# A change to a kernel

A Trainium2 kernel in raw Bass. Each change is traced through the code before it is run; then its result is given, and at the end why.

## The inputs

From the reference program:

~~~python
D_MODEL = 1024
BATCH = 1
SEQ = 512
DEPTH = 1
D_MIX = D_MODEL
D_A = D_MIX // 2
D_B = D_MIX - D_A
N_HEADS_A = 8
HEAD_DIM_A = D_A // N_HEADS_A
N_GROUPS_B = 8
GROUP_DIM_B = D_B // N_GROUPS_B
CHUNK = 128
CONV_WIDTH = 31
D_IN = 2 * D_A + 2 * D_B
D_FF = -(-8 * D_MODEL // (3 * 256)) * 256
N_MOD = 6
EPS = 1e-6
DEPTH_2 = 2
HEAD_DIM = 64
FOX_HEADS = 8
NSA_HEADS = 8
NSA_KV_GROUPS = 2
NSA_GROUP_SIZE = NSA_HEADS // NSA_KV_GROUPS
CMP_BLOCK = 32
CMP_STRIDE = 16
SLC_BLOCK = 64
N_SELECT = 16
WINDOW = 512
Q_BLOCK = 128
POOL_WINDOWS = (2, 4, 8, 16)
POOL_GROUP = D_MODEL // len(POOL_WINDOWS)
FFN_HIDDEN = -(-8 * D_MODEL // (3 * 256)) * 256
RMS_EPS = 1e-6
NEG_INF = -1e30
BIG = 1e30
N_EVEN = (DEPTH_2 + 1) // 2
N_ODD = DEPTH_2 // 2
MIX_WIDTH = (FOX_HEADS + NSA_HEADS) * HEAD_DIM
KV_DIM = NSA_KV_GROUPS * HEAD_DIM
IN_COLS = sum(IN_SIZES)
_drawn_inputs = setup_inputs
def setup_inputs(seed=0):
    out = dict(first_inputs(seed))
    for name, value in second_inputs(seed + 1).items():
        if name != "x":
            out[name + "_2"] = value
    return out
def setup_inputs(seed=0):
    import zlib
    import numpy as np
    out = dict(_drawn_inputs(seed))
    spreads = {}
    factors = {'b_in': 4.644, 'a_ln_g': 4.483, 'a_ln_b': 8.0, 'b_conv_b': 4.27, 'b_gn_b': 6.684}
    for name, (base, spread) in spreads.items():
        noise = np.random.default_rng([zlib.crc32(name.encode()), seed]).standard_normal(out[name].shape)
        drawn = base * np.exp(spread * noise) if base else spread * noise
        out[name] = __import__('jax').numpy.asarray(drawn.astype(out[name].dtype))
    for name, factor in factors.items():
        out[name] = (out[name] * factor).astype(out[name].dtype)
    return out
~~~

## The kernel

This version passes the check below. Parts that the changes do not touch are left out, as marked.

~~~python
from contextlib import ExitStack
import numpy as np
import concourse.bass as bass
from concourse import mybir
F32 = mybir.dt.float32
F32R = mybir.dt.float32r
ALU = mybir.AluOpType
ACT = mybir.ActivationFunctionType
P = 128
S = 512
D = 1024
C = D // P
TC = S // P
DA = D // 2
CA = DA // P
# ... lines 16 to 28 left out
_SIZES = [("c", 8), ("ada_b", 64), ("norm1", 8), ("norm2", 8), ("normf", 8), ("b_in", 16), ("gn_g", 4),
          ("gn_b", 4), ("conv_b", 4), ("conv_w", 4 * TAPS), ("on_a", 4), ("on_b", 4), ("norm_g2", 64),
          ("pool_s", 8)]
COL = {}
_at = 0
for _n, _w in _SIZES:
    COL[_n] = _at
    _at += _w
NVEC = _at
ADA_N = 8
ADA_A = 2 * C
ADA_B = (ADA_N - 2) * C
# ... lines 41 to 50 left out
def build_program(nc, xT, vec, ada_w, w_in, w_out, ffi, ffo, ln_rows, ws, bs, att_w, att_out, bf, pe, w1, w2,
                  pool_w, f2i, f2o, outT):
    ctx = ExitStack()
    with ctx:
# ... lines 55 to 66 left out
        VEC = sb("vec_sb", [P, NVEC])
        MOD = sb("mod", [P, 64])
        GS = sb("gs", [P, 3, C])
        PG = sb("pool_gs", [P, C])
        CACT = sb("c_act", [P, C])
# ... lines 72 to 78 left out
        PS = [ctx.enter_context(nc.psum_tensor(f"bank{i}", [P, S], F32)) for i in range(8)]
        NS, RB = PS[6], PS[7]
        with ExitStack() as life:
            def lb(name, shape, dt=F32):
                return life.enter_context(nc.sbuf_tensor(name, shape, dt))
            U = lb("u_act", [P, CA, S])
            V = lb("v_act", [P, CA, S])
            Y = lb("y_pad", [P, CA, S + TAPS - 1])
            SIG = lb("sig", [P, S])
            CV = lb("conv", [P, CA, S])
# ... lines 89 to 91 left out
            BS = lb("bs_sb", [P, CA, P])
# ... lines 93 to 95 left out
            SELG = lb("selg", [GB, CA, P])
# ... lines 97 to 99 left out
            AAC = lb("ada_acc", [P, ADA_N, D])
            AWB = lb("ada_w", [P, 4, D])
# ... lines 102 to 156 left out
        ev = [sem(f"bank{i}_evacuated") for i in range(2)]
        raw_used = sem("raw_block_used")
        ld_ada = [sem(f"ada_block_loaded{i}") for i in range(4)]
        ada_used = sem("ada_block_added")
        ada_mul = sem("ada_block_multiplied")
        ada_sum = sem("ada_vector_summed")
        ld_x, ld_vec, ld_ln, ld_ws, ld_bs, ld_att = (sem(n) for n in (
            "x_loaded", "vec_loaded", "ln_loaded", "ws_loaded", "bs_loaded", "att_const_loaded"))
        const_ready, pool_chain, c_ready, mod_ready = (sem(n) for n in (
            "const_ready", "pool_chain", "c_ready", "mod_ready"))
# ... lines 167 to 185 left out
        kinds = (("n1", C, 1, C - 1, C, C, C), ("na", CA, 1, CA - 1, CA, CA, CA), ("nb", CA, 1, CA - 1, CA, CA, CA),
# ... lines 187 to 194 left out
        def split_hi(n, par, s, kc, rnd, first=False):
# ... lines 196 to 198 left out
            nc.scalar.activation(WH[par][:, 0:kc * P], RAW[s][:, 0:kc * P], ACT.Copy).then_inc(whi, 1)
# ... lines 200 to 234 left out
        def block(n, par, kc, hi, lo, k0, bank, start, stop, ready=None, between=None):
# ... lines 236 to 269 left out
        def dve_diag(nj_, width):
            nc.vector.wait_ge(n_used, nj_.used + 1)
            nc.vector.tensor_scalar(STAT[:, 0:4], NS[:, 0:4], 1.0 / width, EPS, ALU.mult, ALU.add).then_inc(n_ms, 1)
            nc.vector.wait_ge(n_rs, nj_.count)
            nc.vector.tensor_tensor(DG.rearrange("p (i t) -> p i t", i=TC),
                                    IDN[:, :].rearrange("p (i t) -> p i t", i=1).to_broadcast([P, TC, P]),
                                    STAT[:, 4:8].rearrange("p (i t) -> p i t", t=1).to_broadcast([P, TC, P]),
                                    ALU.mult).then_inc(n_dg, 1)
# ... lines 278 to 280 left out
        def sq_p1(k):
            return (U if k < CA else V)[:, k % CA, :]
# ... lines 283 to 288 left out
        def pool_sum(nj_, K, sq):
            nc.gpsimd.wait_ge(n_sq, nj_.sq + 1)
            for k in range(1, K):
# ... lines 292 to 294 left out
                nc.gpsimd.tensor_tensor(ACC, sq(k), sq(0) if k == 1 else ACC, ALU.add).then_inc(n_acc, 1)
        def act_parts(nj_, K, k0=0, shift=None):
            for k in range(K):
                nc.scalar.wait_ge(n_t, nj_.t + k + 1)
                if shift is None:
                    nc.scalar.activation(HH[:, k0 + k, :], TMP[:, k % 2, :], ACT.Copy).then_inc(n_hi, 1)
# ... lines 301 to 303 left out
        def dve_parts(nj_, K, src, gain, k0=0, shift=None):
            nc.vector.wait_ge(n_rb, nj_.count)
            def low(k):
# ... lines 307 to 310 left out
                else:
                    nc.vector.scalar_tensor_tensor(HL[:, k0 + k, :], TMP[:, k % 2, :], shift(k), hi, ALU.add,
                                                   ALU.subtract).then_inc(n_lo, 1)
            for k in range(K):
                if k >= 2:
                    nc.vector.wait_ge(n_lo, nj_.lo + k - 1)
                nc.vector.scalar_tensor_tensor(TMP[:, k % 2, :], src(k), gain(k), RB[:, :], ALU.mult,
                                               ALU.mult).then_inc(n_t, 1)
# ... lines 319 to 321 left out
        def vcol(name, k):
            return VEC[:, COL[name] + k:COL[name] + k + 1]
        def dve_clear_acc(nj_):
            nc.vector.memset(ACC, 0.0).then_inc(n_acc, 1)
        def dve_gated(nj_, name, m, b, gate0):
            cnt = O0[name] // 2
            nc.vector.wait_ge(mm, m[1])
            nc.vector.scalar_tensor_tensor(X[:, bass.ds(m[0], 1), :], PS[b][:, :].rearrange("p (a s) -> p a s", a=1),
                                           MOD[:, bass.ds(gate0 + m[0], 1)], X[:, bass.ds(m[0], 1), :],
                                           ALU.mult, ALU.add).then_inc(ev[b], 1)
            nc.vector.wait_ge(n_sq, nj_.sq + m[0] + 1)
            nc.vector.wait_ge(n_acc, nj_.acc + m[0] + 1)
            nc.vector.tensor_tensor(ACC, ACC, TMP[:, b, :], ALU.add).then_inc(n_acc, 1)
# ... lines 335 to 337 left out
        def act_m(nj_, name, m, b, done, gain, sqscale=None):
            nc.scalar.wait_ge(mm, done)
            nc.scalar.activation(M[:, bass.ds(m, 1), :], PS[b][:, :].rearrange("p (a s) -> p a s", a=1), ACT.Copy,
                                 scale=gain)
# ... lines 342 to 344 left out
            else:
                nc.scalar.activation(TMP[:, b, :], PS[b][:, :], ACT.Square, scale=sqscale).then_inc(ev[b], 1)
        def dve_m(nj_, name, m, b, half):
            nc.vector.wait_ge(ev[b], O0[name] // 2 + half + 1)
            nc.vector.wait_ge(n_acc, nj_.acc + m + 1)
            nc.vector.tensor_tensor(ACC, ACC, TMP[:, b, :], ALU.add).then_inc(n_acc, 1)
        def dve_add_normed(nj_, xs):
            nc.vector.wait_ge(n_rb, nj_.count)
            def add(k):
                nc.vector.wait_ge(n_t, nj_.t + k + 1)
                nc.vector.tensor_tensor(X[:, k, :], X[:, k, :], TMP[:, k % 2, :], ALU.add).then_inc(xs, 1)
            for k in range(C):
                if k >= 2:
                    nc.vector.wait_ge(xs, k - 1)
                nc.vector.tensor_tensor(TMP[:, k % 2, :], M[:, k, :], RB[:, :], ALU.mult).then_inc(n_t, 1)
                if k >= 1:
                    add(k - 1)
            add(C - 1)
        ff = [{k: sem(f"ffn{j}_{k}") for k in ("hid_hi", "hid_lo")} for j in range(3)]
        xs = [sem(f"x_renewed{j}") for j in range(5)]
        def act_ffi(name, s, g, t):
# ... lines 366 to 369 left out
            else:
                nc.scalar.wait_ge(ev[1], o + 1)
                nc.scalar.activation(FH[:, bass.ds(j, 1), :], TMP2[:, t // 2:t // 2 + 1, :],
                                     ACT.Copy).then_inc(s["hid_hi"], 1)
        def dve_ffi(name, s, g, t):
            j, o = 2 * g + t // 2, O0[name] // 2 + 2 * g + t // 2
            if t % 2 == 1:
# ... lines 377 to 379 left out
                nc.vector.tensor_tensor(TMP2[:, t // 2, :], TMP[:, t // 2, :], PS[1][:, :],
                                        ALU.mult).then_inc(ev[1], 1)
# ... lines 382 to 384 left out
        j1 = {k: sem("p1_" + k) for k in (
            "vt", "vtc", "bn", "bna", "msv", "rsv", "ln1", "ln", "conv", "gm", "xc", "sq", "var", "v32", "sd", "rc",
            "r8t", "r8", "gb", "gx", "yb", "sp", "ya1", "ya")}
# ... lines 388 to 404 left out
        def _(sp):
            sp.dma_start(VEC[:, :], vec).then_inc(ld_vec, 16)
# ... lines 407 to 413 left out
            with sp.Fori(1, 4) as r:
                for s in range(4):
                    sp.wait_ge(raw_used, 4 * (r - 1) + s + 1)
                    load(s, ada_block(4 * r + s), D)
            def load_ada(i, src):
                sp.dma_start(AWB[:, i % 4, :], src).then_inc(ld_ada[i % 4], 16)
            for s in range(4):
                sp.wait_ge(raw_used, ADA_A - 3 + s)
                load(s, w_in[s], D)
                load_ada(s, ada_w[ADA_A + s])
            with sp.Fori(0, 3) as q:
                for t in range(4):
                    sp.wait_ge(wlo, 4 * q + t + 1)
                    load(t, w_in[bass.ds(4 * q + t + 4, 1), :, :].rearrange("a p n -> (a p) n"), D)
                    for i in range(3 * t, 3 * t + 3):
                        sp.wait_ge(ada_used, 12 * q + i + 1)
                        load_ada(i, ada_block(12 * q + i + ADA_A + 4))
            for t in range(4):
                sp.wait_ge(wlo, 13 + t)
                load(t, w_out[t], C * P)
                for i in range(40 + 3 * t, min(43 + 3 * t, ADA_B)):
                    sp.wait_ge(ada_used, i - 3)
# ... lines 436 to 457 left out
            for s in range(4):
                sp.wait_ge(raw_used, ADA_A + s + 1)
# ... lines 460 to 467 left out
        def _(pool):
# ... lines 469 to 485 left out
            chain(pool.affine_select(out=sg, in_=sg, compare_op=ALU.not_equal, fill=1.0, base=0,
                                     pattern=[[-2, CA], [-1, 2], [0, 64]], channel_multiplier=1))
# ... lines 488 to 494 left out
            with pool.Fori(0, ADA_N - 2) as j:
                acc = AAC[:, bass.ds(2 + j, 1), :].rearrange("p a n -> p (a n)")
                for k in range(C):
                    pool.wait_ge(ada_mul, 8 * j + k + 1)
                    if k:
                        pool.wait_ge(ada_used, 8 * j + k)
                    pool.sem_inc(wait_held, 1)
                    pool.tensor_tensor(acc, AWB[:, k % 4, :], acc, ALU.add).then_inc(ada_used, 1)
# ... lines 503 to 507 left out
            for q, sq in (("na", sq_p1), ("nb", lambda k: VT[:, k, :])):
                pool_sum(nj[q], CA, sq)
# ... lines 510 to 530 left out
                                     base=-(CMPB - 1), pattern=[[P, TC], [-16, NCMP]], channel_multiplier=1))
            chain(pool.memset(CM[:, :, :], 1.0))
            chain(pool.affine_select(out=CM[:, :, :], in_=CM[:, :, :], compare_op=ALU.is_ge, fill=0.0,
                                     base=-(CMPB - 1), pattern=[[P, TC], [-16, NCMP]], channel_multiplier=1))
            chain(pool.memset(GTS[:, :, :, :], 1.0))
            for h in range(NH):
                chain(pool.memset(SL[:, h:h + 1], 2.0 ** -(h + 1)))
            pool.memset(STAT[:, 15:16], 0.0).then_inc(const_ready, 1)
            with pool.Fori(0, 4) as it:
                for half in range(2):
                    for i in range(TC):
                        pool.wait_ge(a6["fb"], 8 * it + 4 * half + i + 1)
                        pool.sem_inc(wait_held, 1)
                        dst = FB[:, half, foff(i) + i * P:foff(i) + (i + 1) * P]
                        pool.affine_select(out=dst, in_=dst, compare_op=ALU.is_ge, fill=NEG, base=0,
                                           pattern=[[-1, P]], channel_multiplier=1).then_inc(a6["fbm"], 1)
            for r, q in (("r1", "q1"), ("r2", "q2")):
                pool_rsqrt(nj[r])
                if q == "q2":
                    for w in range(4):
                        chain(pool.iota(PINV[:, w, :], pattern=[[1, 16]], base=1, channel_multiplier=0,
                                        allow_small_or_imprecise_dtypes=True))
                    for w in range(4):
                        chain(pool.tensor_scalar(PINV[:, w, :], PINV[:, w, :], float(2 ** (w + 1)), None, ALU.min))
                    pool.memset(PCS[:, :, 0:16], 0.0).then_inc(p10["z"], 1)
                pool_sum(nj[q], C, sq_m)
                pool_rsqrt(nj[q])
                if q == "q2":
                    for k in range(C):
                        w = 2 ** (k // 2 + 1)
                        pool.wait_ge(p10["cs"], k + 1)
                        if k >= 2:
                            pool.wait_ge(p10["in"], k - 1)
                        pool.tensor_tensor(PTM[:, k % 2, :], PCS[:, k % 2, 16:], PCS[:, k % 2, 16 - w:16 - w + S],
                                           ALU.subtract).then_inc(p10["e"], 1)
            pool_rsqrt(nj["r3"])
            pool_sum(nj["q3"], C, sq_m)
            pool_rsqrt(nj["q3"])
            pool_rsqrt(nj["r4"])
        @blk.tensor
        def _(pe_):
            def ada_sums(j, bank, sem_, count):
                pe_.wait_ge(sem_, count)
                for k in range(C):
                    m = pe_.matmul(bank[:, C * j + k:C * j + k + 1], AAC[:, j, k * P:(k + 1) * P], ONE[:, 0:1],
                                   start=True, stop=True)
# ... lines 577 to 585 stand in the diff
                    block(4 * g + t, t % 2, C, HH, HL, 0, PS[t % 2], True, True, nj["n1"].lo if t == 0 else None)
            pe_.wait_ge(ev[0], 7)
            pe_.wait_ge(ev[1], 7)
            for i in range(TC):
                if i >= 2:
                    pe_.wait_ge(j1["vtc"], i - 1)
# ... lines 592 to 598 stand in the diff
                    pe_.wait_ge(j1["xc"], c - 1)
                pe_.matmul(PS[4 + c % 2][:, :], GD[:, :], CV[:, c, :], start=True, stop=True).then_inc(j1["gm"], 1)
            for c in range(CA):
                pe_.wait_ge(j1["sq"], c + 1)
                for i in range(TC):
# ... lines 604 to 611 stand in the diff
                if c >= 2:
                    pe_.wait_ge(j1["ya1"], c - 1)
                for i in range(TC):
                    for h in range(2):
                        m = pe_.matmul(PS[2 + c % 2][64 * h:64 * h + 64, i * P:(i + 1) * P],
                                       VT[:, i, (2 * c + h) * 64:(2 * c + h + 1) * 64], WS[:, 2 * c + h, :],
                                       start=True, stop=True)
                m.then_inc(j1["sp"], 1)
            pe_.wait_ge(j1["rc"], 1)
            for i in range(TC):
                m = pe_.transpose(RB[0:GB, i * P:(i + 1) * P], R32[:, 2, 8 * i:8 * i + 8], IDN[:, :])
            m.then_inc(j1["r8t"], 1)
            pe_.wait_ge(j1["r8"], 1)
            for c in range(CA):
# ... lines 626 to 641 stand in the diff
                    if t == 0:
# ... lines 643 to 648 stand in the diff
            pe_down("ffo0", ff[0]["hid_lo"])
            pe_sum(nj["nf"])
            pe_bcast(nj["nf"])
            pe_sum(nj["q0"])
            pe_bcast(nj["q0"])
            def lin(name, g, t, ready=None, between=None):
                pe_.wait_ge(ev[t % 2], O0[name] // 2 + 2 * g + t // 2)
                block(N0[name] + 4 * g + t, t % 2, C, HH, HL, 0, PS[t % 2], True, True, ready, between)
            lin("att5", 0, 0, nj["q0"].lo)
            lin("att5", 0, 1)
            lin("att5", 0, 2)
            pe_.wait_ge(a5["cs"], 1)
            for i in range(TC):
                m = pe_.transpose(PS[4][:, i * P:i * P + NH], LF[:, i * P:(i + 1) * P], IDN[0:NH, 0:NH])
            m.then_inc(a5["ct"], 1)
            pe_.wait_ge(ev[1], O0["att5"] // 2 + 1)
            for i in range(TC):
                m = pe_.transpose(PS[5][:, i * P:i * P + 3 * NH], NG[:, i * P:(i + 1) * P], IDN[0:3 * NH, 0:3 * NH])
            m.then_inc(a5["ngt"], 1)
            lin("att5", 0, 3)
            lin("att5", 1, 0)
            lin("att5", 1, 1)
            def v_turn(dst, bank, wait_for, cnt, done, src):
                pe_.wait_ge(wait_for, cnt)
                for i in range(TC):
                    m = pe_.transpose(bank[:, i * P:(i + 1) * P], src[:, i * P:(i + 1) * P], IDN[:, :])
                m.then_inc(done, 1)
            pe_.wait_ge(a5["ctc"], 2)
            v_turn(VST, PS[4], ev[1], O0["att5"] // 2 + 3, a5["vt"], VF)
            pe_.wait_ge(ld_att, 16 * 4)
            for kv in range(2):
                pe_.wait_ge(ev[kv], O0["att5"] // 2 + 2)
                def hidden(j0, j1_):
                    for j in range(j0, j1_):
                        m = pe_.matmul(PS[2 + kv][0:NCMP, 0:P], KE[:, kv, :, j], W1B[:, kv, j, :], start=(j == 0),
                                       stop=(j == CMPB - 1))
                    return m
                lin("att5", 1, 2 + kv, between=lambda k: hidden(4 * k, 4 * k + 4))
                hidden(CMPB - 4, CMPB).then_inc(a5["hc"], 1)
            for kv in range(2):
                pe_.wait_ge(a5["g0"], kv + 1)
                pe_.transpose(PS[2 + kv][:, 128:128 + NCMP], FQ[0:NCMP, kv * P:(kv + 1) * P],
                              IDN[0:NCMP, 0:NCMP]).then_inc(a5["g1t"], 1)
            for kv in range(2):
                pe_.wait_ge(a5["g1"], kv + 1)
                pe_.matmul(PS[2 + kv][:, 256:256 + NCMP], W2B[:, kv, :], G1[:, kv, :], start=True,
# ... lines 695 to 760 left out
                        turn(b + 2)
                        pv(b + 1)
                        turn(b + 3)
                        pv(b + 2)
                        pv(b + 3)
            with pe_.Fori(0, G["att_out"]) as g:
                for t in range(4):
                    if t == 0:
                        pe_.wait_ge(a6["ol"], 8)
                    pe_.wait_ge(ev[t % 2], O0["att_out"] // 2 + 2 * g + t // 2)
                    block(N0["att_out"] + 4 * g + t, t % 2, C, AH, AL, 0, PS[t % 2], True, True)
            pe_sum(nj["r1"])
            pe_bcast(nj["r1"])
            pe_sum(nj["q1"])
            pe_bcast(nj["q1"])
            pe_phase("ffi1", HH, HL, nj["q1"].lo)
            pe_down("ffo1", ff[1]["hid_lo"])
            pe_sum(nj["r2"])
            pe_bcast(nj["r2"])
            pe_sum(nj["q2"])
            pe_bcast(nj["q2"])
            for gr in range(4):
                pe_.wait_ge(ld[gr], 16 * (ROUND["pool"] + 1))
                pe_.wait_ge(p10["in"], 2 * gr + 2)
                for mo in range(2):
                    o = 2 * gr + mo
                    pe_.wait_ge(ev[mo], O0["pool"] // 2 + gr)
                    for k in range(2):
                        m = pe_.matmul(PS[mo][:, :], RAW[gr][:, (2 * mo + k) * P:(2 * mo + k + 1) * P],
                                       PIN[:, 2 * gr + k, :], start=(k == 0), stop=(k == 1))
                    if mo == 0:
                        m.then_inc(p10["d"], 1)
                m.then_inc(raw_used, 1)
            pe_sum(nj["r3"])
            pe_bcast(nj["r3"])
            pe_sum(nj["q3"])
            pe_bcast(nj["q3"])
            pe_phase("ffi2", HH, HL, nj["q3"].lo)
            pe_down("ffo2", ff[2]["hid_lo"])
            pe_sum(nj["r4"])
            pe_bcast(nj["r4"])
        @blk.scalar
        def _(act):
            act.wait_ge(ld_vec, 16)
            act.activation(CACT[:, :], VEC[:, COL["c"]:COL["c"] + C], ACT.Silu).then_inc(c_ready, 1)
            act.wait_ge(ld_x, 16)
            act_squares(nj["n1"], C, lambda k: X[:, k, :], lambda k: None, sq_p1)
# ... lines 808 to 813 stand in the diff
                else:
                    split_hi(n + 2, n % 2, n - 14, C, ROUND["w_out"])
                act.wait_ge(mm, n + 1)
                b, c = n % 2, n // 2
                if n < 8:
                    if n % 2:
                        if c >= 1:
                            act.wait_ge(ev[0], c + 1)
                        act.activation(SIG[:, :], PS[1][:, :], ACT.Sigmoid, bias=vcol("b_in", n)).then_inc(ev[1], 1)
                elif n < 12:
# ... lines 824 to 833 stand in the diff
            for c in range(CA):
                act.wait_ge(j1["xc"], c + 1)
                if c >= 2:
                    act.wait_ge(j1["var"], c - 1)
                act.activation(TMP[:, c % 2, :], CV[:, c, :], ACT.Square).then_inc(j1["sq"], 1)
            act.wait_ge(j1["v32"], 1)
            act.activation(R32[:, 1, :], R32[:, 0, :], ACT.Sqrt).then_inc(j1["sd"], 1)
            act.wait_ge(j1["r8t"], 1)
            act.activation(R8[:, :], RB[0:GB, :], ACT.Copy).then_inc(j1["r8"], 1)
            act_squares(nj["na"], CA, lambda k: YA[:, k, :], lambda k: act.wait_ge(j1["ya"], k + 1), sq_p1)
            for c in range(CA):
                act.wait_ge(j1["gx"], c + 1)
                act.activation(CV[:, c, :], CV[:, c, :], ACT.Silu, bias=vcol("gn_b", c),
                               scale=vcol("gn_g", c)).then_inc(j1["yb"], 1)
            act_squares(nj["nb"], CA, lambda k: CV[:, k, :], lambda k: act.wait_ge(j1["yb"], k + 1), lambda k: VT[:, k, :])
            act_parts(nj["na"], CA)
            act_parts(nj["nb"], CA, k0=CA)
            phase_splits("w_out", act, act_step,
                         lambda g, t: act_gated(nj["n2"], "w_out", 4 * g + t, t % 2, 2 * g + t // 2))
            act_parts(nj["n2"], C, shift=lambda k: MOD[:, 24 + k:25 + k])
            phase_splits("ffi0", act, act_step, lambda g, t: act_ffi("ffi0", ff[0], g, t))
            phase_splits("ffo0", act, act_step,
                         lambda g, t: act_gated(nj["nf"], "ffo0", 2 * g + t // 2, t // 2, g) if t % 2 else None)
            act_squares(nj["q0"], C, lambda k: X[:, k, :], lambda k: act.wait_ge(xs[0], k + 1), sq_m)
            act_parts(nj["q0"], C)
            def evac5(g, t):
                act.wait_ge(mm, N0["att5"] + 4 * g + t + 1)
                bank, b = PS[t % 2], t % 2
                if (g, t) == (0, 0):
                    act.wait_ge(ld_small, 16 * 3)
                    act.activation(LX, bank[0:NH, :], ACT.Identity, bias=BF[:, 0:1]).then_inc(ev[b], 1)
                    act.wait_ge(a5["abs"], 1)
                    act.activation(LE, LA, ACT.Exp, scale=-1.0).then_inc(a5["ex"], 1)
                    act.wait_ge(a5["ex"], 1)
                    act.activation(LA, LE, ACT.Ln, bias=1.0).then_inc(a5["lnx"], 1)
                elif (g, t) == (0, 1):
                    act.activation(NG, bank[0:3 * NH, :], ACT.Sigmoid).then_inc(ev[b], 1)
                elif (g, t) == (1, 0):
                    act.activation(KS[:, :], bank[:, :], ACT.Copy).then_inc(ev[b], 1)
                elif (g, t) == (1, 1):
                    act.activation(VF[:, :], bank[:, :], ACT.Copy).then_inc(ev[b], 1)
                    act.wait_ge(a5["vt"], 1)
                    act.activation(VST[:, :, :], PS[4][:, :].rearrange("p (a b) -> p a b", a=TC), ACT.Copy).then_inc(a5["vtc"], 1)
                elif (g, t) == (1, 2):
                    act.activation(KW[:, :], bank[:, :], ACT.Copy).then_inc(ev[b], 1)
                elif (g, t) == (1, 3):
                    act.activation(VF[:, :], bank[:, :], ACT.Copy).then_inc(ev[b], 1)
# ... lines 881 to 884 left out
                    for kv in range(2):
                        act.wait_ge(a5["g1t"], kv + 1)
                        act.activation(G1[:, kv, :], PS[2 + kv][:, 128:128 + NCMP], ACT.Copy).then_inc(a5["g1"], 1)
                    for kv in range(2):
                        act.wait_ge(a5["kc2"], kv + 1)
                        act.activation(KCF[:, kv, :], PS[2 + kv][:, 256:256 + NCMP], ACT.Copy).then_inc(a5["kcf"], 1)
                    act.wait_ge(a5["vct"], 1)
                    act.activation(VCT[:, :], PS[2][0:NCMP, 384:384 + P], ACT.Copy).then_inc(a5["vctc"], 1)
                    act.wait_ge(a5["vt"], 2)
                    act.activation(VWT[:, :, :], PS[5][:, :].rearrange("p (a b) -> p a b", a=TC), ACT.Copy).then_inc(a5["vtc"], 1)
# ... lines 895 to 898 left out
            def fox_bias(it):
                for half in range(2):
                    act.wait_ge(a6["cb"], 2 * it + half + 1)
                    for i in range(TC):
                        act.activation(FB[:, half, foff(i):foff(i) + (i + 1) * P], PS[2 + half][:, 0:(i + 1) * P],
                                       ACT.Identity, bias=CTS[:, i, half:half + 1], scale=-1.0).then_inc(a6["fb"], 1)
            def heads(it):
                act.wait_ge(a6["fvt"], it + 1)
                act.activation(FVT[:, :, :], PS[4][:, :].rearrange("p (a b) -> p a b", a=TC), ACT.Copy).then_inc(a6["fvc"], 1)
                def exp(x):
                    kind, i, half, L = item(x)
                    act.wait_ge(a6["sc"], 32 * it + x + 1)
                    if kind == "cmp":
                        act.activation(SC[:, x % 8, 0:L], SC[:, x % 8, 0:L], ACT.Exp, scale=-1.0,
                                       bias=AST[:, 0, x:x + 1]).then_inc(a6["ex"], 1)
                    else:
                        act.activation(SC[:, x % 8, 0:L], SC[:, x % 8, 0:L], ACT.Exp, scale=-1.0,
                                       bias=AST[:, 0, x:x + 1], accum_out=AST[:, 1, x:x + 1]).then_inc(a6["ex"], 1)
                def take(x):
# ... lines 918 to 921 left out
                    if kind == "cmp":
                        act.activation(PT[0:NCMP, x % 3, 0:P], PS[4 + x % 2][0:NCMP, 0:P], ACT.Copy).then_inc(a6["pt"], 1)
                    else:
                        act.activation(PT[:, x % 3, 0:L], PS[4 + x % 2][:, 0:L], ACT.Copy).then_inc(a6["pt"], 1)
# ... lines 926 to 934 left out
                act.activation(AH[:, bass.ds(it, 1), :], PS[6][:, :].rearrange("p (a s) -> p a s", a=1),
                               ACT.Copy).then_inc(a6["oh"], 1)
                act.activation(AH[:, bass.ds(it + 4, 1), :], PS[7][:, :].rearrange("p (a s) -> p a s", a=1),
                               ACT.Copy).then_inc(a6["oh"], 1)
            def evac6(g, t):
# ... lines 940 to 942 left out
                act.activation(dst[:, :], bank[:, :], ACT.Copy, scale=(1.0, 0.125)[t in (0, 3)]).then_inc(ev[b], 1)
# ... lines 944 to 948 left out
            def m_phase(name, r, norm_col):
                if name.startswith("ffo"):
                    phase_splits(name, act, act_step, lambda g, t: act_m(
                        nj[r], name, 2 * g + t // 2, t // 2, N0[name] + 4 * g + t + 1,
                        VEC[:, bass.ds(COL["norm_g2"] + norm_col + 2 * g + t // 2, 1)]) if t % 2 else None)
                else:
                    phase_splits(name, act, act_step, lambda g, t: act_m(
                        nj[r], name, 4 * g + t, t % 2, N0[name] + 4 * g + t + 1,
                        VEC[:, bass.ds(COL["norm_g2"] + norm_col + 4 * g + t, 1)]))
# ... lines 958 to 963 left out
            for o in range(C):
# ... lines 965 to 967 left out
                else:
                    act.wait_ge(raw_used, ADA_A + gr + 1)
                act.activation(M[:, o, :], PS[mo][:, :], ACT.Copy, scale=PG[:, o:o + 1])
                act.wait_ge(n_acc, nj["r3"].acc + o)
                act.activation(TMP[:, mo, :], PS[mo][:, :], ACT.Square, scale=vcol("pool_s", o)).then_inc(ev[mo], 1)
# ... lines 973 to 979 left out
        def _(dve):
            dve.memset(AAC[:, 0:2, :], 0.0).then_inc(mod_ready, 1)
            dve.wait_ge(mod_ready, 1)
            dve.wait_ge(c_ready, 1)
            for i in range(ADA_A):
                dve.wait_ge(ld[i % 4], 16 * (i // 4 + 1))
                if i:
                    dve.wait_ge(raw_used, i)
                j, k = divmod(i, C)
                dve.scalar_tensor_tensor(AAC[:, j, :], RAW[i % 4][:, 0:D], CACT[:, k:k + 1], AAC[:, j, :], ALU.mult,
                                         ALU.add).then_inc(raw_used, 1)
# ... lines 991 to 995 left out
            dve.wait_ge(ada_sum, 2)
            dve.tensor_tensor(MOD[:, 0:16], PS[5][:, 0:16], VEC[:, COL["ada_b"]:COL["ada_b"] + 16], ALU.add).then_inc(mod_ready, 1)
            dve.wait_ge(mod_ready, 2)
            def gain(slot, scale0, norm):
                return dve.scalar_tensor_tensor(GS[:, slot, :], MOD[:, scale0:scale0 + C], 1.0,
                                                VEC[:, COL[norm]:COL[norm] + C], ALU.add, ALU.mult)
            gain(0, 8, "norm1").then_inc(mod_ready, 1)
            dve.wait_ge(mod_ready, 3)
            dve_parts(nj["n1"], C, lambda k: X[:, k, :], lambda k: GS[:, 0, k:k + 1], shift=lambda k: MOD[:, k:k + 1])
            taps = [(c, k) for c in range(CA) for k in range(TAPS + 1)]
            done = [0]
            def tap():
                c, k = taps[done[0]]
                w = VEC[:, COL["conv_w"] + TAPS * c + k:COL["conv_w"] + TAPS * c + k + 1]
# ... lines 1010 to 1012 left out
                if k == 0:
                    ins = dve.tensor_scalar(dst, Y[:, c, 0:S], w, vcol("conv_b", c), ALU.mult, ALU.add)
                elif k == 1:
                    ins = dve.tensor_scalar(dst, Y[:, c, 1:1 + S], w, None, ALU.mult)
                elif k < TAPS:
                    ins = dve.scalar_tensor_tensor(dst, Y[:, c, k:k + S], w, dst, ALU.mult, ALU.add)
                else:
                    ins = dve.tensor_tensor(CV[:, c, :], CV[:, c, :], TMP[:, c % 2, :], ALU.add)
                ins.then_inc(j1["conv"], 1)
                done[0] += 1
            for n in range(16):
                if n < 14:
                    split_lo(n + 2, n % 2, (n + 2) % 4, C)
                else:
                    split_lo(n + 2, n % 2, n - 14, C)
                if n < 8 and n % 2:
                    c = n // 2
                    dve.wait_ge(ev[1], c + 2)
                    dve.wait_ge(mm, n)
                    dve.scalar_tensor_tensor(Y[:, c, TAPS - 1:], PS[0][:, :], vcol("b_in", n - 1), SIG[:, :],
                                             ALU.add, ALU.mult).then_inc(ev[0], 1)
                    dve.wait_ge(ev[0], c + 2)
                if n >= 1:
                    for _ in range(DVE_TAPS):
                        if done[0] < len(taps) and (n >= 7 or taps[done[0]][0] <= (n - 1) // 2):
                            tap()
            while done[0] < len(taps):
                tap()
            for i in range(TC):
                dve.wait_ge(j1["vtc"], i + 1)
                dve.bn_stats(BN[:, i, :], VT[:, i, :]).then_inc(j1["bn"], 1)
            for i in range(TC):
                dve.wait_ge(j1["bn"], i + 1)
                dve.bn_aggr(MV[:, i, :], BN[:, i, :]).then_inc(j1["bna"], 1)
            dve.wait_ge(j1["bna"], TC)
            dve.tensor_scalar(STAT[:, 8:12], MV[:, :, 1], EPS, None, ALU.add).then_inc(j1["msv"], 1)
            for c in range(CA):
                dve.wait_ge(j1["gm"], c + 1)
                dve.tensor_tensor(CV[:, c, :], CV[:, c, :], PS[4 + c % 2][:, :], ALU.subtract).then_inc(j1["xc"], 1)
            dve.wait_ge(ld_ln, 16)
            dve.wait_ge(j1["rsv"], 1)
            for i in range(TC):
                dve.scalar_tensor_tensor(VT[:, i, :], VT[:, i, :], MV[:, i, 0:1], LNR[:, 0, :], ALU.subtract,
                                         ALU.mult).then_inc(j1["ln1"], 1)
            for i in range(TC):
                dve.wait_ge(j1["ln1"], i + 1)
                dve.scalar_tensor_tensor(VT[:, i, :], VT[:, i, :], STAT[:, 12 + i:13 + i], LNR[:, 1, :], ALU.mult,
                                         ALU.add).then_inc(j1["ln"], 1)
            dve.wait_ge(j1["var"], CA)
# ... lines 1062 to 1073 stand in the diff
            for c in range(CA):
                dve.wait_ge(j1["sp"], c + 1)
                dve.tensor_tensor(YA[:, c, :].rearrange("p (i t) -> p i t", i=TC),
                                  PS[2 + c % 2][:, :].rearrange("p (i t) -> p i t", i=TC),
                                  BS[:, c:c + 1, :].to_broadcast([P, TC, P]), ALU.add).then_inc(j1["ya1"], 1)
                dve.wait_ge(j1["ya1"], c + 1)
                dve.tensor_tensor(YA[:, c, :], YA[:, c, :], U[:, c, :], ALU.mult).then_inc(j1["ya"], 1)
            for c in range(CA):
                dve.wait_ge(j1["gb"], c + 1)
                dve.tensor_tensor(CV[:, c, :], CV[:, c, :], PS[4 + c % 2][:, :], ALU.mult).then_inc(j1["gx"], 1)
            dve_diag(nj["na"], DA)
            dve_parts(nj["na"], CA, lambda k: YA[:, k, :], lambda k: vcol("on_a", k))
# ... lines 1086 to 1091 stand in the diff
            dve_diag(nj["n2"], D)
            dve_parts(nj["n2"], C, lambda k: X[:, k, :], lambda k: GS[:, 1, k:k + 1],
                      shift=lambda k: MOD[:, 24 + k:25 + k])
            dve.wait_ge(ada_sum, ADA_N)
            dve.tensor_tensor(MOD[:, 40:64], PS[5][:, 40:64], VEC[:, COL["ada_b"] + 40:COL["ada_b"] + 64], ALU.add).then_inc(mod_ready, 1)
            dve.wait_ge(mod_ready, 7)
            gain(2, 56, "normf").then_inc(mod_ready, 1)
            dve.wait_ge(mod_ready, 8)
            phase_splits("ffi0", dve, dve_step, lambda g, t: dve_ffi("ffi0", ff[0], g, t))
            dve.wait_ge(ff[0]["hid_lo"], CF)
            dve_clear_acc(nj["nf"])
            phase_splits("ffo0", dve, dve_step, lambda g, t: dve_gated(
                nj["nf"], "ffo0", (2 * g + t // 2, N0["ffo0"] + 4 * g + t + 1), t // 2, 40) if t % 2 else None)
            dve_diag(nj["nf"], D)
            dve.wait_ge(n_rb, nj["nf"].count)
            for k in range(C):
                if k >= 2:
                    dve.wait_ge(xs[0], k - 1)
                dve.scalar_tensor_tensor(TMP[:, k % 2, :], X[:, k, :], GS[:, 2, k:k + 1], RB[:, :], ALU.mult,
                                         ALU.mult).then_inc(n_t, 1)
                dve.wait_ge(n_t, nj["nf"].t + k + 1)
                dve.tensor_scalar(X[:, k, :], TMP[:, k % 2, :], MOD[:, 48 + k:49 + k], None, ALU.add).then_inc(xs[0], 1)
            dve_diag(nj["q0"], D)
            dve.wait_ge(xs[0], C)
            dve_parts(nj["q0"], C, lambda k: X[:, k, :], lambda k: vcol("norm_g2", k))
            def evac5(g, t):
                done_n = N0["att5"] + 4 * g + t + 1
                if (g, t) == (0, 0):
                    dve.wait_ge(ev[0], O0["att5"] // 2 + 1)
                    dve.scalar_tensor_tensor(LA, LX, -1.0, LX, ALU.mult, ALU.max).then_inc(a5["abs"], 1)
                    dve.memset(LF[:, :], 1.0).then_inc(a5["lf"], 1)
                    dve.wait_ge(a5["lnx"], 1)
                    dve.scalar_tensor_tensor(LE, LX, 0.0, LA, ALU.min, ALU.subtract).then_inc(a5["lf"], 1)
                    dve.wait_ge(a5["lf"], 2)
                    dve.tensor_tensor_scan(LF[:, :], ONES_ROW, LE, 0.0, ALU.mult, ALU.add).then_inc(a5["cs"], 1)
                elif t in (2, 3) and g == 0:
                    kv = t - 2
                    dve.wait_ge(mm, done_n)
                    dve.wait_ge(ld_small, 16 * 3)
                    src = PS[t % 2][:, :].rearrange("p (n j) -> p n j", j=16)
                    pe_v = PEB[:, kv:kv + 1, :]
                    dve.tensor_tensor(KE[:, kv, :, 0:16], src[:, 0:NCMP, :], pe_v[:, :, 0:16].to_broadcast([P, NCMP, 16]),
                                      ALU.add)
                    dve.tensor_tensor(KE[:, kv, :, 16:32], src[:, 1:NCMP + 1, :],
                                      pe_v[:, :, 16:32].to_broadcast([P, NCMP, 16]), ALU.add).then_inc(ev[t % 2], 1)
                    if kv == 0:
                        dve.wait_ge(a5["ct"], 1)
                        dve.tensor_copy(CTK[:, :, :], PS[4][:, :].rearrange("p (i t) -> p i t", i=TC)[:, :, 0:NH]).then_inc(a5["ctc"], 1)
                        dve.wait_ge(a5["ngt"], 1)
                        dve.tensor_copy(GT[:, :, :], PS[5][:, :].rearrange("p (i t) -> p i t", i=TC)[:, :, 0:3 * NH]).then_inc(a5["ctc"], 1)
            ONES_ROW = ONE[0:NH, 0:1].to_broadcast([NH, S])
            for g in range(2):
                for t in range(4):
                    split_lo(N0["att5"] + 4 * g + t + 2, t % 2, (t + 2) % 4, C)
# ... lines 1146 to 1149 left out
            def heads(it):
                def score(x):
# ... lines 1152 to 1160 left out
                    dve.tensor_tensor_reduce(SC[:, x % 8, 0:L], PS[x % 4][:, 0:L], bias, -1.0, 3.0e38, ALU.add,
                                             ALU.min, AST[:, 0, x:x + 1]).then_inc(a6["sc"], 1)
                def stats(g):
# ... lines 1164 to 1166 left out
                    dve.tensor_tensor_reduce(SC[:, x % 8, 0:NCMP], SC[:, x % 8, 0:NCMP], CM[:, i, :], 1.0, 0.0,
                                             ALU.mult, ALU.add, AST[:, 1, x:x + 1]).then_inc(a6["cm"], 1)
# ... lines 1169 to 1175 left out
                def norm(x):
                    kind, i, half, L = item(x)
                    sc = SC[:, x % 8, 0:L]
                    dve.tensor_scalar(sc, sc, AST[:, 2, x:x + 1], GTS[:, i, half, x % 4:x % 4 + 1], ALU.mult,
                                      ALU.mult).then_inc(a6["nm"], 1)
# ... lines 1181 to 1195 left out
            def evac6(g, t):
                if t == 0:
                    dve.tensor_copy(CTS[:, :, :], CTK[:, :, bass.ds(2 * g, 2)]).then_inc(a6["stg"], 1)
                    for half in range(2):
                        h = 2 * g + half
                        dve.tensor_scalar(CSEL[:, half, :], LF[:, :], IDN[0:NH, bass.ds(h, 1)], None, ALU.mult).then_inc(a6["csel"], 1)
                    for half in range(2):
                        h = g + 4 * half
                        dve.tensor_copy(GTS[:, :, half, 1:4], GT[:, :, bass.ds(3 * h, 3)]).then_inc(a6["stg"], 1)
                        dve.tensor_scalar(ALB[:, half, :], DM[:, :], SL[:, bass.ds(h, 1)], None, ALU.mult).then_inc(a6["stg"], 1)
                        dve.tensor_scalar(CLB[:, half, :, :], DC[:, :, :], SL[:, bass.ds(h, 1)], None, ALU.mult).then_inc(a6["stg"], 1)
# ... lines 1207 to 1221 left out
            dve_parts(nj["q1"], C, lambda k: X[:, k, :], lambda k: vcol("norm_g2", 16 + k))
# ... lines 1223 to 1232 left out
            def pool_u(k):
                dve.scalar_tensor_tensor(PUT[:, k, :], X[:, k, :], vcol("norm_g2", 32 + k), RB[:, :], ALU.mult,
                                         ALU.mult).then_inc(p10["u"], 1)
            def pool_scan(k):
# ... lines 1237 to 1239 left out
                dve.tensor_tensor_scan(PCS[:, k % 2, 16:], ONE[:, 0:1].to_broadcast([P, S]), PUT[:, k, :], 0.0,
                                       ALU.mult, ALU.add).then_inc(p10["cs"], 1)
            def pool_mean(k):
# ... lines 1243 to 1245 left out
                dve.tensor_tensor(PTM[:, k % 2, 0:16], PTM[:, k % 2, 0:16], PINV[:, k // 2, :], ALU.mult).then_inc(p10["h"], 1)
                dve.scalar_tensor_tensor(PIN[:, k, 16:], PTM[:, k % 2, 16:], 0.5 ** (k // 2 + 1), PUT[:, k, 16:],
                                         ALU.mult, ALU.subtract)
# ... lines 1249 to 1267 left out
            dve_parts(nj["q3"], C, lambda k: X[:, k, :], lambda k: vcol("norm_g2", 48 + k))
# ... lines 1269 to 1280 left out
def _layout(a):
    w = a["w_in"][0]
    u, v, val, gate = (_blocks(w[:, i * DA:(i + 1) * DA]) for i in range(4))
    order = [x for c in range(CA) for x in (val[c:c + 1], gate[c:c + 1])] + [v, u]
    b = _cols(a["b_in"][0])
    bu, bv, bval, bgate = (b[:, 4 * i:4 * i + 4] for i in range(4))
    b_cols = [x for c in range(CA) for x in (bval[:, c:c + 1], bgate[:, c:c + 1])] + [bv, bu]
    conv = a["b_conv_w"][0].T.reshape(CA, P, TAPS).transpose(1, 0, 2).reshape(P, CA * TAPS)
    vec = np.concatenate([
        _cols(a["c"][0]), _cols(a["ada_b"][0]), _cols(a["ada_f_b"]), _cols(a["norm1_g"][0]), _cols(a["norm2_g"][0]),
# ... lines 1291 to 1306 left out
    out = {
        "xT": a["x"][0].T.reshape(C, P, S).transpose(1, 0, 2), "vec": vec,
        "ada_w": np.concatenate([a["ada_w"][0], a["ada_f_w"]], axis=1).reshape(C, P, ADA_N, D).transpose(
            2, 0, 1, 3).reshape(ADA_N * C, P, D),
# ... lines 1311 to 1332 left out
~~~

## The check

Each version is built for the chip and then run in the instruction-level simulator with its race detector on. The run must end, and the outputs must be finite and agree with the reference within bounds. A version can fail by a data race, a semaphore race, a deadlock, NaN or inf, wrong values, a read of memory that it has not written, or a refusal by the build. The simulator fills memory that was never written with NaN and refuses most reads of bytes that still belong to an earlier tile.

## Change 1, to the kernel above

~~~diff
--- before.py
+++ after.py
@@ -577,9 +577,9 @@
                 m.then_inc(ada_sum, 1)
             pe_.wait_ge(const_ready, 1)
             pe_sum(nj["n1"])
-            for j in range(2):
-                ada_sums(j, PS[5], raw_used, C * (j + 1))
+            ada_sums(0, PS[5], raw_used, C)
             pe_bcast(nj["n1"])
+            ada_sums(1, PS[5], raw_used, 2 * C)
             with pe_.Fori(0, 4) as g:
                 for t in range(4):
                     pe_.wait_ge(ev[t % 2], 2 * g + t // 2 + 1)
@@ -592,7 +592,6 @@
                 for c in range(CA):
                     m = pe_.transpose(PS[2 + i % 2][:, c * P:(c + 1) * P], V[:, c, i * P:(i + 1) * P], IDN[:, :])
                 m.then_inc(j1["vt"], 1)
-            pe_.wait_ge(ev[0], 9)
             for c in range(CA):
                 pe_.wait_ge(j1["conv"], (TAPS + 1) * (c + 1))
                 if c >= 2:
@@ -604,8 +603,6 @@
                     m = pe_.matmul(NS[:, 8 * i + 2 * c:8 * i + 2 * c + 2], TMP[:, c % 2, i * P:(i + 1) * P],
                                    GSEL[:, :], start=True, stop=True)
                 m.then_inc(j1["var"], 1)
-            for j in range(2, 5):
-                ada_sums(j, PS[0], ada_used, C * (j - 1))
             pe_.wait_ge(const_ready, 2)
             pe_.wait_ge(j1["ln"], TC)
             for c in range(CA):
@@ -626,16 +623,16 @@
                 if c >= 2:
                     pe_.wait_ge(j1["gx"], c - 1)
                 pe_.matmul(PS[4 + c % 2][:, :], SELG[:, c, :], R8[:, :], start=True, stop=True).then_inc(j1["gb"], 1)
+            pe_.wait_ge(j1["gx"], CA)
+            ada_sums(2, PS[5], ada_used, C)
             pe_sum(nj["na"])
             pe_bcast(nj["na"])
-            pe_.wait_ge(j1["gx"], CA)
-            ada_sums(5, PS[5], ada_used, C * 4)
+            ada_sums(3, PS[5], ada_used, C * 2)
             pe_sum(nj["nb"])
-            ada_sums(6, PS[5], ada_used, C * 5)
+            ada_sums(4, PS[5], ada_used, C * 3)
             pe_.wait_ge(n_t, nj["na"].t + CA)
             pe_bcast(nj["nb"])
-            ada_sums(7, PS[5], ada_used, C * 6)
-            pe_.wait_ge(mod_ready, 4)
+            ada_sums(5, PS[5], ada_used, C * 4)
             with pe_.Fori(0, G["w_out"]) as g:
                 for t in range(4):
                     pe_.wait_ge(ev[t % 2], O0["w_out"] // 2 + 2 * g + t // 2)
@@ -643,6 +640,8 @@
                         pe_.wait_ge(n_lo, nj["na"].lo + CA)
                         pe_.wait_ge(n_lo, nj["nb"].lo + CA)
                     block(N0["w_out"] + 4 * g + t, t % 2, C, HH, HL, 0, PS[t % 2], True, True)
+            for j in range(6, ADA_N):
+                ada_sums(j, PS[5], ada_used, C * (j - 1))
             pe_sum(nj["n2"])
             pe_bcast(nj["n2"])
             pe_phase("ffi0", HH, HL, nj["n2"].lo)
@@ -808,6 +807,12 @@
             split_hi(0, 0, 0, C, R_P1, first=True)
             split_hi(1, 1, 1, C, R_P1, first=True)
             act_parts(nj["n1"], C, shift=lambda k: MOD[:, k:k + 1])
+            def ada_products(i0):
+                for i in range(i0, i0 + 3):
+                    act.wait_ge(ld_ada[i % 4], 16 * (i // 4 + 1))
+                    act.activation(AWB[:, i % 4, :], AWB[:, i % 4, :], ACT.Copy,
+                                   scale=CACT[:, i % C:i % C + 1]).then_inc(ada_mul, 1)
+            ada_products(0)
             for n in range(16):
                 if n < 14:
                     split_hi(n + 2, n % 2, (n + 2) % 4, C, R_P1 + (n + 2) // 4)
@@ -824,10 +829,8 @@
                     act.activation(V[:, n - 8, :], PS[b][:, :], ACT.Gelu, bias=vcol("b_in", n)).then_inc(ev[b], 1)
                 else:
                     act.activation(U[:, n - 12, :], PS[b][:, :], ACT.Gelu, bias=vcol("b_in", n)).then_inc(ev[b], 1)
-                for i in range(3 * n, 3 * n + 3):
-                    act.wait_ge(ld_ada[i % 4], 16 * (i // 4 + 1))
-                    act.activation(AWB[:, i % 4, :], AWB[:, i % 4, :], ACT.Copy,
-                                   scale=CACT[:, i % C:i % C + 1]).then_inc(ada_mul, 1)
+                if n + 1 < 16:
+                    ada_products(3 * n + 3)
             for i in range(TC):
                 act.wait_ge(j1["vt"], i + 1)
                 act.activation(VT[:, i, :], PS[2 + i % 2][:, :], ACT.Copy).then_inc(j1["vtc"], 1)
@@ -1062,12 +1065,6 @@
             dve.tensor_scalar(R32[:, 0, :], NS[:, 0:32], EPS, None, ALU.add).then_inc(j1["v32"], 1)
             dve.wait_ge(j1["sd"], 1)
             dve.reciprocal(R32[:, 2, :], R32[:, 1, :]).then_inc(j1["rc"], 1)
-            dve.wait_ge(ada_sum, 5)
-            dve.tensor_tensor(MOD[:, 16:40], PS[0][:, 16:40], VEC[:, COL["ada_b"] + 16:COL["ada_b"] + 40], ALU.add).then_inc(mod_ready, 1)
-            dve.tensor_tensor(PG[:, :], VEC[:, COL["pool_s"]:COL["pool_s"] + C],
-                              VEC[:, COL["norm_g2"] + 40:COL["norm_g2"] + 48], ALU.mult).then_inc(mod_ready, 1)
-            dve.wait_ge(mod_ready, 5)
-            gain(1, 32, "norm2").then_inc(mod_ready, 1)
             dve.wait_ge(ld_bs, 16 * HA)
             dve.wait_ge(ev[0], 9)
             dve.wait_ge(ev[1], 9)
@@ -1086,6 +1083,12 @@
             dve_diag(nj["nb"], DA)
             dve_parts(nj["nb"], CA, lambda k: CV[:, k, :], lambda k: vcol("on_b", k), k0=CA)
             dve_clear_acc(nj["n2"])
+            dve.wait_ge(ada_sum, 5)
+            dve.tensor_tensor(MOD[:, 16:40], PS[5][:, 16:40], VEC[:, COL["ada_b"] + 16:COL["ada_b"] + 40], ALU.add).then_inc(mod_ready, 1)
+            dve.tensor_tensor(PG[:, :], VEC[:, COL["pool_s"]:COL["pool_s"] + C],
+                              VEC[:, COL["norm_g2"] + 40:COL["norm_g2"] + 48], ALU.mult).then_inc(mod_ready, 1)
+            dve.wait_ge(mod_ready, 5)
+            gain(1, 32, "norm2").then_inc(mod_ready, 1)
             dve.wait_ge(mod_ready, 6)
             phase_splits("w_out", dve, dve_step, lambda g, t: dve_gated(
                 nj["n2"], "w_out", (4 * g + t, N0["w_out"] + 4 * g + t + 1), t % 2, 16))
~~~

### Trace

1. The hunks.
- H1 (PE): `ada_sums(1, PS[5], raw_used, 2*C)` moves behind `pe_bcast(nj["n1"])`.
- H2 (PE): `pe_.wait_ge(ev[0], 9)` before the `gm` matmuls is removed.
- H3 (PE): `ada_sums(2..4)` into PS[0] are removed.
- H4 (PE): the `gx` wait moves before `pe_sum(na)`; `ada_sums(2..5)` go to PS[5], columns 16:48; `wait_ge(mod_ready, 4)` is removed.
- H5 (PE): `ada_sums(6)` and `(7)` follow the w_out loop, PS[5] columns 48:64.
- H6, H7 (ACT): the AWB products run one trip earlier; `ada_mul`, `ld_ada`.
- H8, H9 (DVE): the `MOD[:, 16:40]` block moves behind `dve_clear_acc(nj["n2"])` and reads PS[5] instead of PS[0].

2. H1, counts. `ada_sum` still counts 1 for j=0 and 2 for j=1. DVE waits `ada_sum >= 2`, reads `PS[5][:, 0:16]`, then runs `dve_parts(n1)`, which waits on `n_rb`. Can `pe_bcast(n1)` now block before j=1? It needs the diag of n1; DVE lines 991 to 995 are left out. The old order had the same bcast and the DVE wait at `ada_sum, 2` follows those lines. `raw_used` reaches 16 from the DVE loop that precedes both. No printed cycle.

3. H2. ev[0] reaches 9 after ACT evacuates trip n=14 from PS[0]. That wait guarded the PS[0] writes of `ada_sums(2..4)`, which H3 removes. The `gm` matmuls write PS[4], PS[5] and read GD, CV; none depends on ev[0]. The spatial matmuls write PS[2], PS[3]. The w_out loop has its own `ev[t % 2]` wait. The earlier read `PS[5][:, 0:16]` precedes the `conv` increments on DVE, and PE waits on `conv`. That edge is intact.

4. H6/H7, deadlock test. Product i waits on load i. SP loads 0..3 after `raw_used`, then in trip (q,t): waits `wlo >= 4q+t+1`, then for local i=3t..3t+2 waits `ada_used >= 12q+i+1` and loads block 12q+i+4. With m=4q+t, blocks 3m+4..3m+6 need `wlo >= m+1` and pool add of blocks 3m..3m+2.
- `ada_products(0)`: blocks 0..2, loaded in the prologue.
- Trip n=0: blocks 3,4,5. Block 3 is in the prologue; 4,5 need m=0: `wlo >= 1`, `ada_used` 1,2, from products 0,1. Met; DVE's first splits precede.
- Trip n: blocks 3n+3 (m=n-1), 3n+4, 3n+5 (m=n): `wlo >= n+1`. ACT has already waited `mm >= n+1`, and block n consumes low split n, so `wlo >= n+1` holds. `ada_used` up to 3n+2 comes from products of trip n-1.
- SP in trip m also loads w_in block m+4 first, which ACT's `split_hi(n+2)` needs at n=m+2. SP reaches trip m after blocks 3m+1..3m+3 are issued, needing `ada_used >= 3m`, products of trip m-2. No cycle.
- Trip 11: blocks 36,37,38; m=11 loads 37..39. Trip 12: 39,40,41; tail t=0 waits `wlo >= 13`, `ada_used >= 37, 38`. Products 36,37 are done. Trip 13: 42, 43, 44 with t=1, `wlo >= 14`. Trip 14: 45, 46, 47 with t=2, `wlo >= 15`, met once `mm >= 15`. Block 47 needs `ada_used >= 44`, product 43 done.
Total 48 products, same order, same slot `i % 4` and scale `i % C`. CACT is written on ACT itself; the waits between sit in `act_parts`, on `n_t` from DVE, which waited `c_ready`. The reordering holds.

5. H4, PS[5] writes. The last reader of PS[5] before is `gx` c=3 (bank 4+1); `pe_.wait_ge(j1["gx"], CA)` precedes `ada_sums(2)`. Does the earlier wait deadlock? DVE's `gx` loop needs `gb`, issued just above, and comes before `dve_diag(na)`. It does not. Counts: j=2 waits `ada_used >= 8` (pool's first vector), j=5 waits 32, j=7 waits 48. These match `C*(j-1)`. Each matmul is `start=True, stop=True`; the Trainium skill, PSUM — Partial Sum Buffer, states that a first matmul clears bits and not data, so columns 16:40 survive later sums.

6. `ada_sum` values: j=2 gives 3, j=3 gives 4, j=4 gives 5, j=5 gives 6, j=6 and 7 give 7 and 8. DVE waits `ada_sum >= 5` and reads `PS[5][:, 16:40]`, written by j=2,3,4. The data is present. The later wait `ada_sum >= ADA_N` = 8 covers columns 40:64.

7. Is the DVE read of `PS[5][:, 16:40]` ordered against PE's `ada_sums(5)`, which writes `PS[5][:, 40:48]`, all 128 partitions, same bank?
- Write before read? DVE waits only `ada_sum >= 5`, one short of j=5. Indirect edges: DVE's preceding `dve_parts(nb)` waits `n_rb` for nb, raised by `pe_bcast(nb)`. `ada_sums(5)` comes after `pe_bcast(nb)` in PE order, so that wait does not cover it. The other waits inside `dve_parts` are on `n_lo` and `n_hi`, from DVE and ACT, and ACT there waits only on `n_t`. `dve_clear_acc` has no wait.
- Read before write? `ada_sums(5)` waits `ada_used >= 32`, from pool. Before it PE waited `n_t >= na.t + CA` and the nb diag, both earlier on DVE than the read. No `mod_ready` wait remains on PE.
So nothing printed orders the two. The same skill page states that two engines on one bank and quadrant collide even on disjoint columns, and that PSUM is to be guarded by bank. In the passing version this read was on PS[0], closed by `wait_ge(mod_ready, 4)`, and the read at 40:64 came after all eight sums. The unordered pair is new. In time the eight small matmuls probably end before DVE finishes four `dve_parts` rounds, yet no semaphore says so.

8. H5 against the same read. `ada_sums(6)` follows the w_out loop. Trips with t from the second use of each bank wait on `ev`, raised by `dve_gated`, which follows `dve.wait_ge(mod_ready, 6)` and thus the completed read. Ordered. The removed `mod_ready >= 4` wait protected PS[0], which DVE no longer reads here; PS[0]'s last evacuation is covered by the loop's `ev` wait.

9. H8/H9, `mod_ready`. Increments 4, 5, then 6, in the old order; waits 5, 6, 7, 8 keep their meaning. `MOD[:, 16:24]` is first read in `dve_gated`, after wait 6. ACT reads `MOD[:, 24+k]` after `n_t` of n2; PG is read far later. The removed block took the wait `ada_sum >= 5` with it; the code after it waits on `ld_bs`, `ev`, `sp`, `gb` itself. AAC and AWB live inside `life`; the later j=6,7 reads precede `pe_sum(n2)`. Lines 102 to 156, which would show aliases, are left out.

10. Weighing. No deadlock, value or build fault appears. One fault stands: DVE's read of PS[5] columns 16:40 and PE's `ada_sums(5)` write to columns 40:48 share a bank with no ordering edge on any schedule. The bytes are disjoint and the two may not overlap in time, so a pass is possible if only byte overlap or real simultaneity is flagged. The forecast is a PSUM bank conflict reported as a data race.

Verdict before the run: it fails with a data race (chance of passing: 36 in 100).

### Result

The version failed with a data race.

~~~text
PsumBankConflict: PSUM bank conflict (core 0): DVE READ(bank5) and the earlier PE WRITE(bank5) both use PSUM bank 5, partitions 0-31, and nothing orders them: the earlier instruction is PE instruction #523 and engine DVE is only synchronized with PE instructions through #515.
Prior Instruction I-1515 :  PE Matmult out=[dt.float32@bank5_set+47:[[512, 128], [1, 1]]] in=[dt.float32@ones_set:[[128, 128], [1, 1]], dt.float32@ada_acc_set+6016:[[8192, 128], [1, 128]]] start_tensor_calc=True stop_tensor_calc=True tile_size=(128, 128) tile_position=(0, 0)  update:S[ada_vector_summed]++1
Current Instruction I-5622 : DVE TensorTensor wait:S[ada_vector_summed]>=5 out=[dt.float32@mod_set+16:[[64, 128], [1, 24]]] in=[dt.float32@bank5_set+16:[[512, 128], [1, 24]], dt.float32@vec_sb_set+24:[[328, 128], [1, 24]]] op=AluOpType.add  update:S[mod_ready]++1
~~~

## Trying a fix

Step 7 found this pair: PE #523, the last matmul of `ada_sums(5)` (bank5+47), against the DVE read at bank5+16, synchronized only through #515. Waiting for six sums orders the write first; a PE wait would also serve but hold the tensor queue.

~~~diff
--- before.py
+++ after.py
@@ -1084,5 +1084,5 @@
             dve_parts(nj["nb"], CA, lambda k: CV[:, k, :], lambda k: vcol("on_b", k), k0=CA)
             dve_clear_acc(nj["n2"])
-            dve.wait_ge(ada_sum, 5)
+            dve.wait_ge(ada_sum, 6)
             dve.tensor_tensor(MOD[:, 16:40], PS[5][:, 16:40], VEC[:, COL["ada_b"] + 16:COL["ada_b"] + 40], ALU.add).then_inc(mod_ready, 1)
             dve.tensor_tensor(PG[:, :], VEC[:, COL["pool_s"]:COL["pool_s"] + C],
~~~

Six counts include the last matmul of `ada_sums(5)`, and sums 6 and 7 follow the w_out loop, whose `ev` waits need `dve_gated` after the read. No deadlock appears: sum 5 needs `ada_used >= 32` and a PE wait on `n_t` that DVE has already met. Sums 6 and 7 reach `ada_sum` in PE order after the counted ones. The left-out lines, with aliases of `AAC`, could hide a second fault, but a pass is likely. Chance of passing: 84 in 100.

The patched version passed the check.

The pass confirms that the wait count was the fault; the patched version was not run on a chip. The patch cures it: the raised wait orders the write of `ada_sums(5)` before the read, and sums 6 and 7 still come after it. The read now also waits for sum 5, whose columns it does not need. The moves of the change stay, and no other printed place shows the slip.

## Why change 1 failed

The rule is in the message and in the Trainium skill, PSUM — Partial Sum Buffer: two engines must be ordered per bank and quadrant, disjoint columns or not. Before the change the read used `PS[0]`, with `pe_.wait_ge(mod_ready, 4)` ahead of the w_out blocks. On a chip, when the two accesses overlap in time, that page reports a collision error and mostly wrong read data; not run.

The trace in hindsight. The forecast of the failure was right, and step 7 decided it. The counts of step 4 hold: trip n-1 makes products 3n..3n+2, which cover the needed `ada_used >= 3n+2`. Step 2 rested on left-out DVE lines and a vague appeal to the old order, step 9 on unseen aliases; the patched version keeps those lines and passes, which settles both for the simulator. Step 10's doubt is settled: the checker flags unordered same-bank use on disjoint columns. The run of the patched version showed no second fault.

To carry over. When matmul outputs or their reader are moved into a PSUM bank that another engine uses, list every access of another engine to that bank in the same quadrants, whatever its columns, and check that semaphores order each of them before or after the moved access, directly or through a chain of waits.
